# A change to a kernel

A Trainium2 kernel in raw Bass. Each change is traced through the code before it is run; then its result is given, and at the end why.

## The inputs

From the reference program:

~~~python
D_MODEL = 1024
BATCH = 1
SEQ = 1024
DEPTH = 1
HEAD_DIM = 64
D_MIX = D_MODEL
D_ATTN = D_MIX // 2
D_POOL = D_MIX // 4
D_CONV = D_MIX // 4
N_ATTN_HEADS = D_ATTN // HEAD_DIM
POOL_WINDOWS = (2, 4, 8, 16)
N_POOL_GROUPS = len(POOL_WINDOWS)
POOL_GROUP_DIM = D_POOL // N_POOL_GROUPS
N_CONV_HEADS = D_CONV // HEAD_DIM
CONV_WIDTH = 3
D_FF = 2816
Q_BLOCK = 128
RMS_EPS = 1e-6
IN_SPLITS = (D_ATTN, D_ATTN, D_ATTN, N_ATTN_HEADS, D_POOL, D_CONV, D_CONV, D_CONV)
D_IN = sum(IN_SPLITS)
kernel_name = "hymba_style_fox_pool_shortconv_macaron"
_drawn_inputs = setup_inputs
def setup_inputs(seed: int = 0) -> dict:
    key = jax.random.key(seed)
    ks = jax.random.split(key, 16)
    f32 = jnp.float32
    def nrm(k, shape, fan_in):
        return jax.random.normal(k, shape, f32) * (fan_in ** -0.5)
    def gain(k, shape):
        return 1.0 + 0.1 * jax.random.normal(k, shape, f32)
    return {
        "x": jax.random.normal(ks[0], (BATCH, SEQ, D_MODEL), f32),
        "norm_ffn1": gain(ks[1], (DEPTH, D_MODEL)),
        "w_ffn1_in": nrm(ks[2], (DEPTH, D_MODEL, 2 * D_FF), D_MODEL),
        "w_ffn1_out": nrm(ks[3], (DEPTH, D_FF, D_MODEL), D_FF),
        "norm_mix": gain(ks[4], (DEPTH, D_MODEL)),
        "w_mix_in": nrm(ks[5], (DEPTH, D_MODEL, D_IN), D_MODEL),
        "b_forget": 3.0 + 0.5 * jax.random.normal(ks[6], (DEPTH, N_ATTN_HEADS), f32),
        "w_pool": nrm(ks[7], (DEPTH, N_POOL_GROUPS, POOL_GROUP_DIM, POOL_GROUP_DIM), POOL_GROUP_DIM),
        "pool_scale": gain(ks[8], (DEPTH, D_POOL)),
        "conv_w": nrm(ks[9], (DEPTH, CONV_WIDTH, D_CONV), CONV_WIDTH),
        "w_mix_out": nrm(ks[10], (DEPTH, D_MIX, D_MODEL), D_MIX),
        "norm_ffn2": gain(ks[11], (DEPTH, D_MODEL)),
        "w_ffn2_in": nrm(ks[12], (DEPTH, D_MODEL, 2 * D_FF), D_MODEL),
        "w_ffn2_out": nrm(ks[13], (DEPTH, D_FF, D_MODEL), D_FF),
        "norm_final": gain(ks[14], (D_MODEL,)),
    }
def setup_inputs(seed=0):
    import zlib
    import numpy as np
    out = dict(_drawn_inputs(seed))
    spreads = {}
    factors = {}
    for name, (base, spread) in spreads.items():
        noise = np.random.default_rng([zlib.crc32(name.encode()), seed]).standard_normal(out[name].shape)
        drawn = base * np.exp(spread * noise) if base else spread * noise
        out[name] = __import__('jax').numpy.asarray(drawn.astype(out[name].dtype))
    for name, factor in factors.items():
        out[name] = (out[name] * factor).astype(out[name].dtype)
    return out
~~~

## The kernel

This version passes the check below. Parts that the changes do not touch are left out, as marked.

~~~python
from contextlib import ExitStack
import concourse.bass as bass
from concourse import mybir
F32 = mybir.dt.float32
F32R = mybir.dt.float32r
ALU = mybir.AluOpType
ACT = mybir.ActivationFunctionType
AX = mybir.AxisListType
P = 128
D = 1024
T = 1024
KD = D // P
NT = T // P
BANK = 512
F = 2816
PAIR = 2 * P
GROUPS = F // PAIR
TURNS = (GROUPS - 1) // 2
HEADS = 8
HD = 64
D_ATTN = HEADS * HD
COL_Q, COL_K, COL_V = 0, D_ATTN, 2 * D_ATTN
COL_F = 3 * D_ATTN
COL_POOL = COL_F + HEADS
COL_CB = COL_POOL + PAIR
COL_CC = COL_CB + PAIR
COL_CH = COL_CC + PAIR
WINDOWS = (2, 4, 8, 16)
WMAX = WINDOWS[-1]
TAPS = 3
EPS = 1e-6
SCALE = HD ** -0.5
MASKED = -1.0e30
HI, LO = 0, 1
PASSES = ((LO, HI), (HI, LO), (HI, HI))
V_NORM1, V_MIX, V_NORM2, V_FINAL = 0, KD, 2 * KD, 3 * KD
V_CONV = 4 * KD
V_PSCALE = V_CONV + 2 * TAPS
V_BFORGET = V_PSCALE + 2
V_COUNT = V_BFORGET + 1
V_ALL = V_COUNT + 2 * WMAX
(N_POOL, N_CC, N_CH, N_CB, N_OUT_POOL, N_V0, N_V1, N_OUT_CONV,
 N_Q0, N_Q1, N_K0, N_K1, N_OUT_A0, N_OUT_A1) = range(3 * GROUPS, 3 * GROUPS + 14)
N_FFN = (0, N_OUT_A1 + 1)
X_FFN1 = KD
X_MIX = X_FFN1 + KD * GROUPS
X_ATTN = X_MIX + 2 * KD
X_FFN2 = X_ATTN + KD
X_END = X_FFN2 + KD * GROUPS
X_BASE = (X_FFN1, X_FFN2)
QG = 2 * P
STEPS = HEADS * NT
TURN = 2 * NT
HEAD_GROUPS = T // QG
TURN_GROUPS = 2 * HEAD_GROUPS
FILL = 9
LOOPS = STEPS // TURN - 1
ITERATIONS = STEPS + 5
Y_SPLIT_AT = (0, 4)
PROBS = 4
KB = 1024
SBUF_START, SBUF_END = 16512, 229344
def gate_pair(g):
    return 3 * g - 1 if g else 0
def down_pair(g):
    return 3 * g + 4 if g < GROUPS - 1 else 3 * GROUPS - 1
def trunk(nc, x, w1_in, w1_out, wm_in, wm_out, w_pool, w2_in, w2_out, vectors, out):
    with ExitStack() as ctx:
        def sem(name):
            return ctx.enter_context(nc.semaphore(name))
# ... lines 71 to 77 left out
        def keep(name, shape, dt):
            size = 4
            for n in shape[1:]:
                size *= n
            offset = place[0]
            place[0] += (size + 31) // 32 * 32
            return at(offset, name, shape, dt)
# ... lines 85 to 88 left out
        ident = keep("ident", [P, P], F32)
# ... lines 90 to 93 left out
        head_mask = keep("head_mask", [P, HEADS], F32)
        ms = keep("ms", [P, NT], F32)
        root = keep("root", [P, NT], F32)
        newton = keep("newton", [P, NT], F32)
        r_col = keep("r_col", [P, NT], F32)
        sums_x = keep("sums_x", [P, NT], F32)
        stat = keep("stat", [P, 4, 2], F32)
        head_col = keep("head_col", [P, 1], F32)
        wf_raw = keep("wf_raw", [P, KD, HEADS], F32)
        a0 = place[0]
# ... lines 104 to 117 left out
        q_plain = at(a0 + 96 * KB, "q_plain", [P, 4, T], F32)
        k_plain = at(a0 + 112 * KB, "k_plain", [P, 4, T], F32)
        q_st = at(a0 + 0 * KB, "q_st", [P, 2, T], F32R)
        k_hi = at(a0 + 8 * KB, "k_hi", [P, 2, T], F32R)
        k_lo = at(a0 + 16 * KB, "k_lo", [P, 2, T], F32R)
        v_st = at(a0 + 24 * KB, "v_st", [P, 2, NT, 2 * HD], F32R)
        decay_k = at(a0 + 32 * KB, "decay_k", [P, T], F32R)
        decay_h = at(a0 + 36 * KB, "decay_h", [P, 2, T], F32R)
        decay_q = at(a0 + 44 * KB, "decay_q", [P, T], F32R)
        pt = at(a0 + 48 * KB, "pt", [P, 2, NT, QG], F32R)
        prob = at(a0 + 64 * KB, "prob", [P, PROBS, T], F32)
# ... lines 129 to 136 left out
        def row(s, quadrant):
            return tmp[32 * quadrant:32 * quadrant + HEADS, s, :]
# ... lines 139 to 144 left out
        ps = ctx.enter_context(nc.psum_tensor("ps", [P, 8, BANK], F32))
        def unit(slot):
            return ps[:, 2 * slot:2 * slot + 2, :].rearrange("p b n -> p (b n)")
        def f32(ap):
            return ap.bitcast(F32)
        def halves(b):
            return slice(HD * b, HD * b + HD), slice(HD - HD * b, P - HD * b)
        def of_pair(a, rows, h, j):
            return a[rows, bass.ds(h // 2 + j, 1), :].rearrange("p a t -> p (a t)")
        def v_of(h, j):
            return v_plain[:, :, bass.ds(HD * h + 2 * HD * j, HD)]
        def y_of(g):
            rows, _ = halves(g // HEAD_GROUPS % 2)
            q = g % HEAD_GROUPS
            return y_f[rows, q * QG:(q + 1) * QG]
        def pipeline(engine, iteration):
            for t in range(FILL):
                iteration(t, 0)
            with engine.Fori(0, LOOPS) as j:
                for t in range(FILL, FILL + TURN):
                    iteration(t, j)
            for t in range(FILL + LOOPS * TURN, ITERATIONS):
                iteration(t, 0)
        def steps_done(r, j):
            return r + 1 + TURN * j
        def groups_done(g, j):
            return g + 1 + TURN_GROUPS * j
        def heads_done(h, j, parts=1):
            return parts * (h + 1) + parts * 2 * j
        def flat(w, part):
            return w[:, part, :, :].rearrange("p a b -> p (a b)")
        x_loaded = [sem("x_loaded%d" % c) for c in range(4)]
# ... lines 177 to 185 left out
        mask_ready = sem("mask_ready")
# ... lines 187 to 233 left out
        decay_hi = sem("decay_hi")
        decay_lo = sem("decay_lo")
        decay_ready = sem("decay_ready")
        stack_hi = sem("stack_hi")
        stack_split = sem("stack_split")
        head_picked = sem("head_picked")
        decay_picked = sem("decay_picked")
        scores_ready = sem("scores_ready")
        max_found = sem("max_found")
        max_ready = sem("max_ready")
        exp_done = sem("exp_done")
        recip_ready = sem("recip_ready")
        prob_ready = sem("prob_ready")
        transposed = sem("transposed")
        pt_hi = sem("pt_hi")
        pt_split = sem("pt_split")
        pv_ready = sem("pv_ready")
        y_low = sem("y_low")
        y_summed = sem("y_summed")
        attn_y_hi = sem("attn_y_hi")
        attn_y_split = sem("attn_y_split")
# ... lines 255 to 257 left out
        UNITS = ("pool0", "pool1", "cc0", "cc1", "ch0", "ch1", "cb0", "cb1", "pm0", "pm1",
                 "v0a", "v0b", "v1a", "v1b", "f", "q0", "q1", "q2", "q3", "k0", "k1", "k2", "k3")
        SLOT = dict(zip(UNITS, (0, 1, 2, 3, 0, 1, 2, 3, 0, 1,
                                2, 3, 0, 1, 2, 3, 0, 1, 2, 3, 0, 1, 2)))
        NORM_SLOT = 3
        def done(name):
            return UNITS.index(name) + 1
        def counter(c, j):
            return lambda m, a: m * c + a + 2 * m * j
        def pair_at(base, n, j):
            return (base + n) % 2, 16 * ((base + n) // 2 + 1) + 48 * j
        block = ctx.enter_context(nc.Block())
        @block.sync
        def _(sp):
            def columns(w, col):
                return w.rearrange("(k p) f -> p k f", p=P)[:, :, bass.ds(col, PAIR)]
            def rows(w, chunk):
                return w.rearrange("(c p) d -> p c d", p=P)[:, bass.ds(chunk, 2), :]
            def load(base, n, j, src, chunks):
                slot, _ = pair_at(base, n, j)
                if base + n >= 2:
                    sp.wait_ge(weights_split, base + n - 1 + 6 * j)
                dst = raw[:, slot, :].rearrange("p (c f) -> p c f", c=chunks)
                sp.dma_start(dst, src).then_inc(raw_loaded[slot], 16)
            def swiglu(s, w_in, w_out):
                def gate_up(c, j):
                    group = counter(c, j)
                    load(N_FFN[s], gate_pair(c), j, columns(w_in, group(PAIR, 0)), KD)
                    load(N_FFN[s], gate_pair(c) + 1, j, columns(w_in, group(PAIR, F)), KD)
                def down(c, j):
                    load(N_FFN[s], down_pair(c), j, rows(w_out, counter(c, j)(2, 0)), 2)
                gate_up(0, 0)
                gate_up(1, 0)
                down(0, 0)
                with sp.Fori(0, TURNS - 1) as j:
                    for c in (1, 2):
                        gate_up(c + 1, j)
                        down(c, j)
                gate_up(GROUPS - 1, 0)
                down(GROUPS - 2, 0)
                down(GROUPS - 1, 0)
            for c in range(4):
                sp.dma_start(x_in[:, 2 * c:2 * c + 2, :],
                             x.rearrange("(c p) d -> p c d", p=P)[:, 2 * c:2 * c + 2, :])\
                    .then_inc(x_loaded[c], 16)
            swiglu(0, w1_in, w1_out)
            for n, src, chunks in (
                    (N_POOL, columns(wm_in, COL_POOL), KD), (N_CC, columns(wm_in, COL_CC), KD),
                    (N_CH, columns(wm_in, COL_CH), KD), (N_CB, columns(wm_in, COL_CB), KD),
                    (N_OUT_POOL, rows(wm_out, 4), 2),
                    (N_V0, columns(wm_in, COL_V), KD), (N_V1, columns(wm_in, COL_V + PAIR), KD),
                    (N_OUT_CONV, rows(wm_out, 6), 2),
                    (N_Q0, columns(wm_in, COL_Q), KD), (N_Q1, columns(wm_in, COL_Q + PAIR), KD),
                    (N_K0, columns(wm_in, COL_K), KD), (N_K1, columns(wm_in, COL_K + PAIR), KD),
                    (N_OUT_A0, rows(wm_out, 0), 2), (N_OUT_A1, rows(wm_out, 2), 2)):
                load(0, n, 0, src, chunks)
            swiglu(1, w2_in, w2_out)
            for c in range(NT):
                sp.wait_ge(out_ready[c % 2], c // 2 + 1)
                sp.dma_start(out[c * P:(c + 1) * P, :], x_out[:, c, :]).then_inc(out_stored, 16)
            sp.wait_ge(out_stored, 16 * NT)
        @block.gpsimd
        def _(pool):
            pool.dma_start(vec[:, :], vectors).then_inc(vec_loaded, 16)
            pool.dma_start(wf_raw[:, :, :], wm_in.rearrange("(k p) f -> p k f", p=P)
                           [:, :, COL_F:COL_F + HEADS]).then_inc(wf_loaded, 16)
            pool.memset(ones2[:, :], 1.0)
            pool.memset(tri[:, :], 0.0)
            pool.memset(ident[:, :], 0.0).then_inc(consts_cleared, 1)
            pool.wait_ge(consts_cleared, 1)
            pool.affine_select(out=ident[:, :], in_=ident[:, :], compare_op=ALU.not_equal, fill=1.0,
                               base=0, pattern=[[-1, P]], channel_multiplier=1)
            pool.affine_select(out=tri[:, :], in_=tri[:, :], compare_op=ALU.is_ge, fill=MASKED,
                               base=0, pattern=[[-1, P]], channel_multiplier=1)\
                .then_inc(consts_ready, 1)
            pool.wait_ge(r_rows_ready, 2)
            pool.memset(wp_raw[:, :, :], 0.0).then_inc(wp_cleared, 1)
            pool.wait_ge(wp_cleared, 1)
            for g in range(len(WINDOWS)):
                h = (g % 2) * HD
                pool.dma_start(wp_raw[h:h + HD, g // 2, h:h + HD], w_pool[g, :, :])\
                    .then_inc(wp_loaded, 16)
        @block.scalar
        def _(act):
            def copy(dst, src, scale=1.0):
                return act.activation(dst, src, ACT.Copy, scale=scale)
            def split_hi(w, base, n, j=0):
                slot, loaded = pair_at(base, n, j)
                act.wait_ge(raw_loaded[slot], loaded)
                copy(flat(w, HI), raw[:, slot, :]).then_inc(weights_hi, 1)
            def gain_hi(k, v):
                act.activation(xg[:, HI, k, :], xt[:, k, :], ACT.Identity,
                               scale=vec[:, v + k:v + k + 1]).then_inc(xg_hi, 1)
            def square(s, k):
                if k >= 2:
                    act.wait_ge(sumsq_added, (KD - 1) * (s - 1) + k - 1)
                act.activation(tmp[:, min(k, 1), :], xt[:, k, :], ACT.Square)\
                    .then_inc(square_ready, 1)
            def gain_and_square(s, before, v):
                for k in range(KD):
                    act.wait_ge(x_updated, before + k + 1)
                    gain_hi(k, v)
                    square(s, k)
            def root_step(s):
                act.wait_ge(ms_ready, s + 1)
                act.activation(root[:, :], ms[:, :], ACT.Sqrt).then_inc(root_ready, 1)
# ... lines 364 to 381 left out
                def split_down(c, j):
                    act.wait_ge(x_psum_ready, counter(c, j)(KD, x0))
                    split_hi(w_o, base, down_pair(c), j)
# ... lines 385 to 464 left out
            act.wait_ge(decay_summed, 1)
            copy(decay_k[0:HEADS, :], row(1, 0), 1 / SCALE).then_inc(decay_hi, 1)
            act.wait_ge(decay_hi, 1)
            copy(decay_q[64:64 + HEADS, :], f32(decay_k[0:HEADS, :]), -1.0)
            act.wait_ge(decay_lo, 1)
            copy(decay_q[96:96 + HEADS, :], f32(decay_k[32:32 + HEADS, :]), -1.0)\
                .then_inc(decay_ready, 1)
            act.wait_ge(proj_taken, done("k3"))
            def stack(h, j, i):
                b = h % 2
                own, other = halves(b)
                dst, src = ((q_st[own, b, :], of_pair(q_plain, own, h, j)),
                            (k_hi[own, b, :], of_pair(k_plain, own, h, j)),
                            (k_hi[other, b, :], of_pair(k_plain, own, h, j)),
                            (v_st[:, b, :, 0:HD], v_of(h, j)))[i]
                copy(dst, src).then_inc(stack_hi, 1)
            def iteration(t, j):
                if 2 <= t < STEPS + 2:
                    r = t - 2
                    nk, to = r % NT + 1, P * (r % 2)
                    act.wait_ge(transposed, steps_done(r, j))
                    if r % 2 == 0 and r >= 2:
                        act.wait_ge(pv_ready, groups_done(r // 2 - 1, j))
                    copy(pt[:, HI, 0:nk, to:to + P],
                         unit(2)[:, 0:nk * P].rearrange("p (k q) -> p k q", k=nk))\
                        .then_inc(pt_hi, 1)
                if t < STEPS:
                    s, n = t % 2, P * (t % NT + 1)
                    if t >= PROBS:
                        act.wait_ge(transposed, steps_done(t - PROBS, j))
                    act.wait_ge(max_ready, steps_done(t, j))
                    act.activation(prob[:, t % PROBS, 0:n], unit(s)[:, 0:n], ACT.Exp,
                                   bias=stat[:, 1, s:s + 1], scale=SCALE,
                                   accum_out=stat[:, 2, s:s + 1]).then_inc(exp_done, 1)
                if t >= TURN and t % TURN in Y_SPLIT_AT:
                    pair, half = t // TURN - 1, Y_SPLIT_AT.index(t % TURN)
                    last = HEAD_GROUPS + HEAD_GROUPS // 2 * (half + 1) - 1
                    cols = slice(half * BANK, (half + 1) * BANK)
                    act.wait_ge(y_summed, groups_done(TURN_GROUPS * pair + last, j))
                    copy(y_hi[:, bass.ds(pair + j, 1), cols].rearrange("p a t -> p (a t)"),
                         y_f[:, cols]).then_inc(attn_y_hi, 1)
                if t >= 4 and t % 2 == 0 and t // 2 - 2 < STEPS // 2:
                    g = t // 2 - 2
                    act.wait_ge(pv_ready, groups_done(g, j))
                    if g > 0 and g % TURN_GROUPS in (0, HEAD_GROUPS // 2):
                        act.wait_ge(attn_y_split, 2 * (g // TURN_GROUPS) - 1
                                    + g % TURN_GROUPS // 2 + 2 * j)
                    copy(y_of(g), ps[HD:2 * HD, 6 + g % 2, 0:QG]).then_inc(y_low, 1)
                if 3 <= t % NT < 7 and t // NT + 1 < HEADS:
                    h = t // NT + 1
                    if t % NT == 3 and h >= 2:
                        act.wait_ge(pv_ready, groups_done(HEAD_GROUPS * (h - 1) - 1, j))
                    stack(h, j, t % NT - 3)
                if t == STEPS - 6:
                    split_hi(out_w[0], 0, N_OUT_A0)
                if t == STEPS - 5:
                    act.wait_ge(stack_split, HEADS)
                    split_hi(out_w[1], 0, N_OUT_A1)
            for i in range(4):
                stack(0, 0, i)
            pipeline(act, iteration)
            split_hi(w_a, N_FFN[1], 0)
            gain_and_square(2, X_FFN2 - KD, V_NORM2)
            act.wait_ge(x_psum_ready, X_FFN2)
            split_hi(w_b, N_FFN[1], 1)
# ... lines 530 to 544 left out
        def _(dve):
            steps = [0]
            def link(ins):
                steps[0] += 1
                ins.then_inc(chain, 1)
                dve.wait_ge(chain, steps[0])
            def mul(dst, a, b):
                return dve.tensor_tensor(out=dst, in0=a, in1=b, op=ALU.mult)
            def add(dst, a, b):
                return dve.tensor_tensor(out=dst, in0=a, in1=b, op=ALU.add)
            def lo_part(dst, value, hi):
                return dve.tensor_tensor(out=dst, in0=value, in1=f32(hi), op=ALU.subtract)
            def scaled_lo(dst, value, scale, hi):
                return dve.scalar_tensor_tensor(out=dst, in0=value, scalar=scale, in1=f32(hi),
                                                op0=ALU.mult, op1=ALU.subtract)
            def split_lo(w, base, n, j=0):
                slot, _ = pair_at(base, n, j)
                dve.wait_ge(weights_hi, base + n + 1 + 6 * j)
                lo_part(flat(w, LO), raw[:, slot, :], flat(w, HI)).then_inc(weights_split, 1)
            def gain_lo(s, k, v):
                dve.wait_ge(xg_hi, KD * s + k + 1)
                scaled_lo(xg[:, LO, k, :], xt[:, k, :], vec[:, v + k:v + k + 1], xg[:, HI, k, :])\
                    .then_inc(xg_split, 1)
            def residual(k, factor, at_count, last_count, cols=slice(0, T), psum=None):
                dve.wait_ge(x_psum_ready, at_count)
                dve.wait_ge(x_updated, last_count)
                dve.scalar_tensor_tensor(out=xt[:, k, cols], in0=psum, scalar=factor,
                                         in1=xt[:, k, cols], op0=ALU.mult, op1=ALU.add)\
                    .then_inc(x_updated, 1)
            def sum_square(s, k):
                dve.wait_ge(square_ready, KD * (s - 1) + k + 1)
                if k >= 2:
                    dve.wait_ge(sumsq_added, (KD - 1) * (s - 1) + k - 1)
                add(tmp[:, 0, :], tmp[:, 0, :], tmp[:, 1, :]).then_inc(sumsq_added, 1)
# ... lines 579 to 594 left out
            def spread_rms(s):
                dve.wait_ge(r_bcast_ready, s + 1)
                dve.tensor_copy(r_rows[:, :], unit(NORM_SLOT)).then_inc(r_rows_ready, 1)
                dve.wait_ge(r_rows_ready, s + 1)
            def split_and_sum(s, v, update):
                for k in range(KD + 1):
                    if k < KD:
                        update(k)
                    if k > 0:
                        gain_lo(s, k - 1, v)
                    if k > 1:
                        sum_square(s, k - 1)
            def norm(s):
                inverse_rms(s)
                spread_rms(s)
# ... lines 610 to 629 left out
                def update(c, j, k):
                    i = counter(c, j)
                    residual(k, 0.5, i(KD, x0 + k + 1), i(KD, x0 + k + 1 - KD), psum=unit(k % 4))
                def split_gate(c, j):
                    split_lo(w_a, base, gate_pair(c), j)
                def split_up(c, j):
                    split_lo(w_b, base, gate_pair(c) + 1, j)
                def split_down(c, j):
                    split_lo(w_o, base, down_pair(c), j)
# ... lines 639 to 677 left out
            def take(name, dst):
                dve.wait_ge(proj_ready, done(name))
                return mul(dst, unit(SLOT[name]), r_rows[:, :])
            def taken_and_linked(name, ins):
                ins.then_inc(proj_taken, 1)
                dve.wait_ge(proj_taken, done(name))
            def window(dst, src, shift, rows=slice(0, P)):
                link(add(dst[rows, WMAX:], src[rows, WMAX:], src[rows, WMAX - shift:T + WMAX - shift]))
# ... lines 686 to 805 left out
            dve.wait_ge(decay_hi, 1)
            scaled_lo(decay_k[32:32 + HEADS, :], row(1, 0), 1 / SCALE, decay_k[0:HEADS, :])\
                .then_inc(decay_lo, 1)
            dve.wait_ge(mask_ready, 1)
            dve.wait_ge(decay_ready, 1)
            dve.wait_ge(proj_taken, done("k3"))
            def stack(h, j, i):
                b = h % 2
                own, other = halves(b)
                k = of_pair(k_plain, own, h, j)
                dst, value, hi = ((q_st[other, b, :], of_pair(q_plain, own, h, j), q_st[own, b, :]),
                                  (k_lo[own, b, :], k, k_hi[own, b, :]),
                                  (k_lo[other, b, :], k, k_hi[own, b, :]),
                                  (v_st[:, b, :, HD:2 * HD], v_of(h, j), v_st[:, b, :, 0:HD]))[i]
                dve.wait_ge(stack_hi, 4 * h + i + 1 + 8 * j)
                last = lo_part(dst, value, hi)
                if i == 3:
                    last.then_inc(stack_split, 1)
            def pick_head(h, j):
                if h > 0:
                    dve.wait_ge(decay_picked, heads_done(h - 1, j))
                dve.tensor_copy(head_col[:, :], head_mask[:, bass.ds(h + 2 * j, 1)])\
                    .then_inc(head_picked, 1)
            def pick_decay(h, j):
                dve.wait_ge(head_picked, heads_done(h, j))
                dve.tensor_scalar(decay_h[:, h % 2, :], f32(decay_k[:, :]), head_col[:, 0:1], None,
                                  ALU.mult).then_inc(decay_picked, 1)
            def iteration(t, j):
                if t >= 5 and t % 2 == 1 and (t - 5) // 2 < STEPS // 2:
                    g = (t - 5) // 2
                    dve.wait_ge(y_low, groups_done(g, j))
                    add(y_of(g), ps[0:HD, 6 + g % 2, 0:QG], y_of(g)).then_inc(y_summed, 1)
                if 1 <= t < STEPS + 1:
                    r = t - 1
                    s, n = r % 2, P * (r % NT + 1)
                    dve.wait_ge(exp_done, steps_done(r, j))
                    dve.reciprocal(stat[:, 3, s:s + 1], stat[:, 2, s:s + 1])\
                        .then_inc(recip_ready, 1)
                    dve.wait_ge(recip_ready, steps_done(r, j))
                    dve.tensor_scalar(prob[:, r % PROBS, 0:n], prob[:, r % PROBS, 0:n],
                                      stat[:, 3, s:s + 1], None, ALU.mult).then_inc(prob_ready, 1)
                if 2 <= t < STEPS + 2:
                    r = t - 2
                    nk, to = r % NT + 1, P * (r % 2)
                    dve.wait_ge(pt_hi, steps_done(r, j))
                    lo_part(pt[:, LO, 0:nk, to:to + P],
                            unit(2)[:, 0:nk * P].rearrange("p (k q) -> p k q", k=nk),
                            pt[:, HI, 0:nk, to:to + P]).then_inc(pt_split, 1)
                if t < STEPS:
                    s, n = t % 2, P * (t % NT + 1)
                    dve.wait_ge(scores_ready, steps_done(t, j))
                    dve.tensor_reduce(stat[:, 0, s:s + 1], unit(s)[:, 0:n], AX.X, ALU.max)\
                        .then_inc(max_found, 1)
                    dve.wait_ge(max_found, steps_done(t, j))
                    dve.tensor_scalar(stat[:, 1, s:s + 1], stat[:, 0, s:s + 1], -SCALE, None,
                                      ALU.mult).then_inc(max_ready, 1)
                if t // NT + 1 < HEADS:
                    h = t // NT + 1
                    if t % NT == 1:
                        pick_head(h, j)
                    if t % NT == 2:
                        pick_decay(h, j)
                    if 3 <= t % NT < 7:
                        stack(h, j, t % NT - 3)
                if t >= TURN and t % TURN in Y_SPLIT_AT:
                    pair, half = t // TURN - 1, Y_SPLIT_AT.index(t % TURN)
                    cols = slice(half * BANK, (half + 1) * BANK)
                    at_pair = bass.ds(pair + j, 1)
                    dve.wait_ge(attn_y_hi, 2 * pair + half + 1 + 2 * j)
                    lo_part(y_lo[:, at_pair, cols].rearrange("p a t -> p (a t)"), y_f[:, cols],
                            y_hi[:, at_pair, cols].rearrange("p a t -> p (a t)"))\
                        .then_inc(attn_y_split, 1)
                if t == STEPS - 6:
                    split_lo(out_w[0], 0, N_OUT_A0)
                if t == STEPS - 5:
                    split_lo(out_w[1], 0, N_OUT_A1)
            for i in range(4):
                stack(0, 0, i)
            pick_head(0, 0)
            pick_decay(0, 0)
            pipeline(dve, iteration)
            split_lo(w_a, N_FFN[1], 0)
            split_and_sum(2, V_NORM2, lambda k: residual(k, 1.0, X_ATTN + k + 1, X_ATTN + k + 1 - KD,
# ... lines 889 to 905 left out
        def _(pe):
# ... lines 907 to 1066 left out
            def attention_output(k, chunks):
                for half in range(2):
                    cols = slice(half * BANK, (half + 1) * BANK)
                    for q in chunks:
                        for a, b in PASSES:
                            last = pe.matmul(ps[:, 2 * (k % 4) + half, :],
                                             out_w[q // 2][:, a, q % 2, k * P:(k + 1) * P],
                                             (y_hi, y_lo)[b][:, q, cols],
                                             start=(q == 0 and (a, b) == PASSES[0]),
                                             stop=(q == 3 and (a, b) == PASSES[-1]))
                return last
            def iteration(t, j):
                if t >= 4 and t % 2 == 0 and (t - 4) // 2 < STEPS // 2:
                    g = (t - 4) // 2
                    b, q = g // HEAD_GROUPS % 2, g % HEAD_GROUPS
                    pe.wait_ge(pt_split, steps_done(2 * g + 1, j))
                    if g >= 2:
                        pe.wait_ge(y_summed, groups_done(g - 2, j))
                    chunks = 2 * q + 2
                    for c in range(chunks):
                        start = max(0, c * P - q * QG)
                        for part in (LO, HI):
                            last = pe.matmul(ps[:, 6 + g % 2, start:QG], v_st[:, b, c, :],
                                             pt[:, part, c, start:QG],
                                             start=(c == 0 and part == LO),
                                             stop=(c == chunks - 1 and part == HI))
                    last.then_inc(pv_ready, 1)
                if 2 <= t < STEPS + 2:
                    r = t - 2
                    pe.wait_ge(prob_ready, steps_done(r, j))
                    if r >= 1:
                        pe.wait_ge(pt_split, steps_done(r - 1, j))
                    for c in range(r % NT + 1):
                        last = pe.transpose(unit(2)[:, c * P:(c + 1) * P],
                                            prob[:, r % PROBS, c * P:(c + 1) * P], ident[:, :])
                    last.then_inc(transposed, 1)
                if t < STEPS:
                    h, qb, s = t // NT, t % NT, t % 2
                    b, n = h % 2, P * (qb + 1)
                    if qb == 0:
                        pe.wait_ge(decay_picked, heads_done(h, j))
                        pe.wait_ge(stack_split, heads_done(h, j))
                    if t >= 2:
                        pe.wait_ge(exp_done, steps_done(t - 2, j))
                    queries = slice(qb * P, (qb + 1) * P)
                    for bank in range((n + BANK - 1) // BANK):
                        keys = slice(bank * BANK, min(n, (bank + 1) * BANK))
                        diagonal = keys.stop == n
                        dst = unit(s)[:, keys]
                        pe.matmul(dst, q_st[:, b, queries], k_lo[:, b, keys],
                                  start=True, stop=False)
                        pe.matmul(dst, q_st[:, b, queries], k_hi[:, b, keys],
                                  start=False, stop=False)
                        pe.matmul(dst, decay_q[:, queries], decay_h[:, b, keys],
                                  start=False, stop=not diagonal)
                    pe.matmul(unit(s)[:, queries], ident_r[:, :], causal_r[:, :],
                              start=False, stop=True).then_inc(scores_ready, 1)
                if t == STEPS + 1:
                    pe.wait_ge(weights_split, N_OUT_A1 + 1)
                    pe.wait_ge(attn_y_split, 6)
                    pe.wait_ge(exp_done, STEPS)
                    attention_output(0, range(3))
                if t == STEPS + 2:
                    attention_output(1, range(3))
                    attention_output(2, range(3))
            pipeline(pe, iteration)
            pe.wait_ge(attn_y_split, 8)
            for k in range(KD):
                if k == 3:
                    pe.wait_ge(y_summed, STEPS // 2)
                if k >= 4:
                    pe.wait_ge(x_updated, X_ATTN + k - 3)
                attention_output(k, range(3, 4) if k < 3 else range(4)).then_inc(x_psum_ready, 1)
            swiglu(1)
            sum_rows(3)
# ... lines 1142 to 1151 left out
def kernel(**inputs):
# ... lines 1153 to 1155 left out
    def chunked(a):
        return np.ascontiguousarray(np.asarray(a).reshape(-1, P).T)
# ... lines 1158 to 1178 left out
    args = [nc.dram_tensor(n, a.shape, mybir.dt.from_np(a.dtype), kind="ExternalInput").ap()
            for n, a in arrays.items()]
    out = nc.dram_tensor("out_x", (T, D), F32, kind="ExternalOutput").ap()
# ... lines 1182 to 1185 left out
~~~

## The check

Each version is built for the chip and then run in the instruction-level simulator with its race detector on. The run must end, and the outputs must be finite and agree with the reference within bounds. A version can fail by a data race, a semaphore race, a deadlock, NaN or inf, wrong values, a read of memory that it has not written, or a refusal by the build. The simulator fills memory that was never written with NaN and refuses most reads of bytes that still belong to an earlier tile.

## Change 1, to the kernel above

~~~diff
--- before.py
+++ after.py
@@ -48,15 +48,16 @@
 X_FFN2 = X_ATTN + KD
 X_END = X_FFN2 + KD * GROUPS
 X_BASE = (X_FFN1, X_FFN2)
+LAG = 3
 QG = 2 * P
 STEPS = HEADS * NT
 TURN = 2 * NT
 HEAD_GROUPS = T // QG
 TURN_GROUPS = 2 * HEAD_GROUPS
-FILL = 9
+FILL = 11
 LOOPS = STEPS // TURN - 1
-ITERATIONS = STEPS + 5
-Y_SPLIT_AT = (0, 4)
+ITERATIONS = STEPS + 7
+Y_HI_AT, Y_LO_AT = (1, 5), (2, 6)
 PROBS = 4
 KB = 1024
 SBUF_START, SBUF_END = 16512, 229344
@@ -97,7 +98,10 @@
         newton = keep("newton", [P, NT], F32)
         r_col = keep("r_col", [P, NT], F32)
         sums_x = keep("sums_x", [P, NT], F32)
-        stat = keep("stat", [P, 4, 2], F32)
+        row_max = keep("row_max", [P, 2], F32)
+        exp_bias = keep("exp_bias", [P, 2], F32)
+        exp_sum = keep("exp_sum", [P, PROBS], F32)
+        exp_inv = keep("exp_inv", [P, PROBS], F32)
         head_col = keep("head_col", [P, 1], F32)
         wf_raw = keep("wf_raw", [P, KD, HEADS], F32)
         a0 = place[0]
@@ -165,6 +169,19 @@
                     iteration(t, j)
             for t in range(FILL + LOOPS * TURN, ITERATIONS):
                 iteration(t, 0)
+        def blocks(t, offset):
+            h, rest = divmod(t - offset, NT)
+            return h + 1 if rest == 0 and 0 <= h + 1 < HEADS else None
+        def banks_done(r, j, bank=1):
+            count = [min(i, 4) + 2 * max(i - 4, 0) for i in range(NT + 1)]
+            return (r // NT * count[NT] + (count[r % NT] + 1 if bank == 0 else count[r % NT + 1])
+                    + 2 * count[NT] * j)
+        def pt_banks(r):
+            nk = r % NT + 1
+            return [(0, slice(0, min(nk, 4)))] + ([(1, slice(4, nk))] if nk > 4 else [])
+        def chunks_in_psum(keys):
+            return unit(2)[:, keys.start * P:keys.stop * P]\
+                .rearrange("p (k q) -> p k q", k=keys.stop - keys.start)
         def steps_done(r, j):
             return r + 1 + TURN * j
         def groups_done(g, j):
@@ -234,15 +251,21 @@
         decay_hi = sem("decay_hi")
         decay_lo = sem("decay_lo")
         decay_ready = sem("decay_ready")
-        stack_hi = sem("stack_hi")
-        stack_split = sem("stack_split")
+        key_hi = sem("key_hi")
+        query_hi = sem("query_hi")
+        value_hi = sem("value_hi")
+        key_lo = sem("key_lo")
+        query_split = sem("query_split")
+        value_split = sem("value_split")
+        key_doubled = sem("key_doubled")
+        key_stacked = sem("key_stacked")
         head_picked = sem("head_picked")
         decay_picked = sem("decay_picked")
         scores_ready = sem("scores_ready")
         max_found = sem("max_found")
         max_ready = sem("max_ready")
         exp_done = sem("exp_done")
-        recip_ready = sem("recip_ready")
+        inverted = sem("inverted")
         prob_ready = sem("prob_ready")
         transposed = sem("transposed")
         pt_hi = sem("pt_hi")
@@ -337,6 +360,25 @@
                 h = (g % 2) * HD
                 pool.dma_start(wp_raw[h:h + HD, g // 2, h:h + HD], w_pool[g, :, :])\
                     .then_inc(wp_loaded, 16)
+            pool.wait_ge(mask_ready, 1)
+            pool.wait_ge(decay_ready, 1)
+            for h in range(HEADS):
+                b = h % 2
+                own, other = halves(b)
+                if h > 0:
+                    pool.wait_ge(key_stacked, h)
+                pool.tensor_copy(head_col[:, :], head_mask[:, h:h + 1]).then_inc(head_picked, 1)
+                pool.wait_ge(head_picked, h + 1)
+                if h >= 2:
+                    pool.wait_ge(scores_ready, NT * (h - 1))
+                pool.tensor_scalar(decay_h[:, b, :], f32(decay_k[:, :]), head_col[:, 0:1], None,
+                                   ALU.mult).then_inc(decay_picked, 1)
+                pool.wait_ge(decay_picked, h + 1)
+                pool.wait_ge(key_hi, h + 1)
+                pool.tensor_copy(k_hi[other, b, :], f32(k_hi[own, b, :])).then_inc(key_doubled, 1)
+                pool.wait_ge(key_doubled, h + 1)
+                pool.wait_ge(key_lo, h + 1)
+                pool.tensor_copy(k_lo[other, b, :], f32(k_lo[own, b, :])).then_inc(key_stacked, 1)
         @block.scalar
         def _(act):
             def copy(dst, src, scale=1.0):
@@ -470,59 +512,62 @@
             copy(decay_q[96:96 + HEADS, :], f32(decay_k[32:32 + HEADS, :]), -1.0)\
                 .then_inc(decay_ready, 1)
             act.wait_ge(proj_taken, done("k3"))
-            def stack(h, j, i):
-                b = h % 2
-                own, other = halves(b)
-                dst, src = ((q_st[own, b, :], of_pair(q_plain, own, h, j)),
-                            (k_hi[own, b, :], of_pair(k_plain, own, h, j)),
-                            (k_hi[other, b, :], of_pair(k_plain, own, h, j)),
-                            (v_st[:, b, :, 0:HD], v_of(h, j)))[i]
-                copy(dst, src).then_inc(stack_hi, 1)
+            def keys(h, j):
+                own, _ = halves(h % 2)
+                if h >= 2:
+                    act.wait_ge(pv_ready, groups_done(HEAD_GROUPS * (h - 1) - 1, j))
+                copy(k_hi[own, h % 2, :], of_pair(k_plain, own, h, j)).then_inc(key_hi, 1)
+            def queries(h, j):
+                own, _ = halves(h % 2)
+                copy(q_st[own, h % 2, :], of_pair(q_plain, own, h, j)).then_inc(query_hi, 1)
+            def values(h, j):
+                copy(v_st[:, h % 2, :, 0:HD], v_of(h, j)).then_inc(value_hi, 1)
             def iteration(t, j):
-                if 2 <= t < STEPS + 2:
-                    r = t - 2
-                    nk, to = r % NT + 1, P * (r % 2)
+                if LAG <= t < STEPS + LAG:
+                    r = t - LAG
+                    to = P * (r % 2)
                     act.wait_ge(transposed, steps_done(r, j))
                     if r % 2 == 0 and r >= 2:
                         act.wait_ge(pv_ready, groups_done(r // 2 - 1, j))
-                    copy(pt[:, HI, 0:nk, to:to + P],
-                         unit(2)[:, 0:nk * P].rearrange("p (k q) -> p k q", k=nk))\
-                        .then_inc(pt_hi, 1)
+                    for _, part in pt_banks(r):
+                        copy(pt[:, HI, part, to:to + P], chunks_in_psum(part)).then_inc(pt_hi, 1)
+                if t >= 5 and t % 2 == 1 and (t - 5) // 2 < STEPS // 2:
+                    g = (t - 5) // 2
+                    act.wait_ge(pv_ready, groups_done(g, j))
+                    if g > 0 and g % TURN_GROUPS in (0, HEAD_GROUPS // 2):
+                        before = 2 * (g // TURN_GROUPS) - 1 + g % TURN_GROUPS // 2
+                        if before > 0:
+                            act.wait_ge(attn_y_split, before + 2 * j)
+                    copy(y_of(g), ps[HD:2 * HD, 6 + g % 2, 0:QG]).then_inc(y_low, 1)
                 if t < STEPS:
                     s, n = t % 2, P * (t % NT + 1)
                     if t >= PROBS:
                         act.wait_ge(transposed, steps_done(t - PROBS, j))
                     act.wait_ge(max_ready, steps_done(t, j))
                     act.activation(prob[:, t % PROBS, 0:n], unit(s)[:, 0:n], ACT.Exp,
-                                   bias=stat[:, 1, s:s + 1], scale=SCALE,
-                                   accum_out=stat[:, 2, s:s + 1]).then_inc(exp_done, 1)
-                if t >= TURN and t % TURN in Y_SPLIT_AT:
-                    pair, half = t // TURN - 1, Y_SPLIT_AT.index(t % TURN)
+                                   bias=exp_bias[:, s:s + 1], scale=SCALE,
+                                   accum_out=exp_sum[:, t % PROBS:t % PROBS + 1])\
+                        .then_inc(exp_done, 1)
+                if t >= TURN and t % TURN in Y_HI_AT:
+                    pair, half = t // TURN - 1, Y_HI_AT.index(t % TURN)
                     last = HEAD_GROUPS + HEAD_GROUPS // 2 * (half + 1) - 1
                     cols = slice(half * BANK, (half + 1) * BANK)
                     act.wait_ge(y_summed, groups_done(TURN_GROUPS * pair + last, j))
                     copy(y_hi[:, bass.ds(pair + j, 1), cols].rearrange("p a t -> p (a t)"),
                          y_f[:, cols]).then_inc(attn_y_hi, 1)
-                if t >= 4 and t % 2 == 0 and t // 2 - 2 < STEPS // 2:
-                    g = t // 2 - 2
-                    act.wait_ge(pv_ready, groups_done(g, j))
-                    if g > 0 and g % TURN_GROUPS in (0, HEAD_GROUPS // 2):
-                        act.wait_ge(attn_y_split, 2 * (g // TURN_GROUPS) - 1
-                                    + g % TURN_GROUPS // 2 + 2 * j)
-                    copy(y_of(g), ps[HD:2 * HD, 6 + g % 2, 0:QG]).then_inc(y_low, 1)
-                if 3 <= t % NT < 7 and t // NT + 1 < HEADS:
-                    h = t // NT + 1
-                    if t % NT == 3 and h >= 2:
-                        act.wait_ge(pv_ready, groups_done(HEAD_GROUPS * (h - 1) - 1, j))
-                    stack(h, j, t % NT - 3)
-                if t == STEPS - 6:
+                for offset, stage in ((4, keys), (5, queries), (NT, values)):
+                    h = blocks(t, offset)
+                    if h is not None:
+                        stage(h, j)
+                if t == STEPS - 5:
                     split_hi(out_w[0], 0, N_OUT_A0)
-                if t == STEPS - 5:
-                    act.wait_ge(stack_split, HEADS)
+                if t == STEPS - 4:
+                    act.wait_ge(value_split, HEADS)
                     split_hi(out_w[1], 0, N_OUT_A1)
-            for i in range(4):
-                stack(0, 0, i)
+            keys(0, 0)
+            queries(0, 0)
             pipeline(act, iteration)
+            act.wait_ge(transposed, STEPS)
             split_hi(w_a, N_FFN[1], 0)
             gain_and_square(2, X_FFN2 - KD, V_NORM2)
             act.wait_ge(x_psum_ready, X_FFN2)
@@ -806,83 +851,68 @@
             dve.wait_ge(decay_hi, 1)
             scaled_lo(decay_k[32:32 + HEADS, :], row(1, 0), 1 / SCALE, decay_k[0:HEADS, :])\
                 .then_inc(decay_lo, 1)
-            dve.wait_ge(mask_ready, 1)
-            dve.wait_ge(decay_ready, 1)
             dve.wait_ge(proj_taken, done("k3"))
-            def stack(h, j, i):
-                b = h % 2
-                own, other = halves(b)
-                k = of_pair(k_plain, own, h, j)
-                dst, value, hi = ((q_st[other, b, :], of_pair(q_plain, own, h, j), q_st[own, b, :]),
-                                  (k_lo[own, b, :], k, k_hi[own, b, :]),
-                                  (k_lo[other, b, :], k, k_hi[own, b, :]),
-                                  (v_st[:, b, :, HD:2 * HD], v_of(h, j), v_st[:, b, :, 0:HD]))[i]
-                dve.wait_ge(stack_hi, 4 * h + i + 1 + 8 * j)
-                last = lo_part(dst, value, hi)
-                if i == 3:
-                    last.then_inc(stack_split, 1)
-            def pick_head(h, j):
-                if h > 0:
-                    dve.wait_ge(decay_picked, heads_done(h - 1, j))
-                dve.tensor_copy(head_col[:, :], head_mask[:, bass.ds(h + 2 * j, 1)])\
-                    .then_inc(head_picked, 1)
-            def pick_decay(h, j):
-                dve.wait_ge(head_picked, heads_done(h, j))
-                dve.tensor_scalar(decay_h[:, h % 2, :], f32(decay_k[:, :]), head_col[:, 0:1], None,
-                                  ALU.mult).then_inc(decay_picked, 1)
+            def keys(h, j):
+                own, _ = halves(h % 2)
+                dve.wait_ge(key_hi, heads_done(h, j))
+                lo_part(k_lo[own, h % 2, :], of_pair(k_plain, own, h, j), k_hi[own, h % 2, :])\
+                    .then_inc(key_lo, 1)
+            def queries(h, j):
+                own, other = halves(h % 2)
+                dve.wait_ge(query_hi, heads_done(h, j))
+                lo_part(q_st[other, h % 2, :], of_pair(q_plain, own, h, j), q_st[own, h % 2, :])\
+                    .then_inc(query_split, 1)
+            def values(h, j):
+                dve.wait_ge(value_hi, heads_done(h, j))
+                lo_part(v_st[:, h % 2, :, HD:2 * HD], v_of(h, j), v_st[:, h % 2, :, 0:HD])\
+                    .then_inc(value_split, 1)
             def iteration(t, j):
-                if t >= 5 and t % 2 == 1 and (t - 5) // 2 < STEPS // 2:
-                    g = (t - 5) // 2
+                if t >= 6 and t % 2 == 0 and (t - 6) // 2 < STEPS // 2:
+                    g = (t - 6) // 2
                     dve.wait_ge(y_low, groups_done(g, j))
                     add(y_of(g), ps[0:HD, 6 + g % 2, 0:QG], y_of(g)).then_inc(y_summed, 1)
+                if LAG <= t < STEPS + LAG:
+                    r = t - LAG
+                    to = P * (r % 2)
+                    for bank, part in pt_banks(r):
+                        dve.wait_ge(pt_hi, banks_done(r, j, bank))
+                        lo_part(pt[:, LO, part, to:to + P], chunks_in_psum(part),
+                                pt[:, HI, part, to:to + P]).then_inc(pt_split, 1)
                 if 1 <= t < STEPS + 1:
                     r = t - 1
-                    s, n = r % 2, P * (r % NT + 1)
+                    i = r % PROBS
                     dve.wait_ge(exp_done, steps_done(r, j))
-                    dve.reciprocal(stat[:, 3, s:s + 1], stat[:, 2, s:s + 1])\
-                        .then_inc(recip_ready, 1)
-                    dve.wait_ge(recip_ready, steps_done(r, j))
-                    dve.tensor_scalar(prob[:, r % PROBS, 0:n], prob[:, r % PROBS, 0:n],
-                                      stat[:, 3, s:s + 1], None, ALU.mult).then_inc(prob_ready, 1)
-                if 2 <= t < STEPS + 2:
-                    r = t - 2
-                    nk, to = r % NT + 1, P * (r % 2)
-                    dve.wait_ge(pt_hi, steps_done(r, j))
-                    lo_part(pt[:, LO, 0:nk, to:to + P],
-                            unit(2)[:, 0:nk * P].rearrange("p (k q) -> p k q", k=nk),
-                            pt[:, HI, 0:nk, to:to + P]).then_inc(pt_split, 1)
+                    dve.reciprocal(exp_inv[:, i:i + 1], exp_sum[:, i:i + 1]).then_inc(inverted, 1)
+                    dve.wait_ge(inverted, steps_done(r, j))
+                    probs = prob[:, i, 0:P * (r % NT + 1)]
+                    dve.tensor_scalar(probs, probs, exp_inv[:, i:i + 1], None, ALU.mult)\
+                        .then_inc(prob_ready, 1)
                 if t < STEPS:
                     s, n = t % 2, P * (t % NT + 1)
                     dve.wait_ge(scores_ready, steps_done(t, j))
-                    dve.tensor_reduce(stat[:, 0, s:s + 1], unit(s)[:, 0:n], AX.X, ALU.max)\
+                    dve.tensor_reduce(row_max[:, s:s + 1], unit(s)[:, 0:n], AX.X, ALU.max)\
                         .then_inc(max_found, 1)
                     dve.wait_ge(max_found, steps_done(t, j))
-                    dve.tensor_scalar(stat[:, 1, s:s + 1], stat[:, 0, s:s + 1], -SCALE, None,
+                    dve.tensor_scalar(exp_bias[:, s:s + 1], row_max[:, s:s + 1], -SCALE, None,
                                       ALU.mult).then_inc(max_ready, 1)
-                if t // NT + 1 < HEADS:
-                    h = t // NT + 1
-                    if t % NT == 1:
-                        pick_head(h, j)
-                    if t % NT == 2:
-                        pick_decay(h, j)
-                    if 3 <= t % NT < 7:
-                        stack(h, j, t % NT - 3)
-                if t >= TURN and t % TURN in Y_SPLIT_AT:
-                    pair, half = t // TURN - 1, Y_SPLIT_AT.index(t % TURN)
+                for offset, stage in ((5, keys), (6, queries), (NT + 1, values)):
+                    h = blocks(t, offset)
+                    if h is not None:
+                        stage(h, j)
+                if t >= TURN and t % TURN in Y_LO_AT:
+                    pair, half = t // TURN - 1, Y_LO_AT.index(t % TURN)
                     cols = slice(half * BANK, (half + 1) * BANK)
                     at_pair = bass.ds(pair + j, 1)
                     dve.wait_ge(attn_y_hi, 2 * pair + half + 1 + 2 * j)
                     lo_part(y_lo[:, at_pair, cols].rearrange("p a t -> p (a t)"), y_f[:, cols],
                             y_hi[:, at_pair, cols].rearrange("p a t -> p (a t)"))\
                         .then_inc(attn_y_split, 1)
-                if t == STEPS - 6:
+                if t == STEPS - 4:
                     split_lo(out_w[0], 0, N_OUT_A0)
-                if t == STEPS - 5:
+                if t == STEPS - 3:
                     split_lo(out_w[1], 0, N_OUT_A1)
-            for i in range(4):
-                stack(0, 0, i)
-            pick_head(0, 0)
-            pick_decay(0, 0)
+            keys(0, 0)
+            queries(0, 0)
             pipeline(dve, iteration)
             split_lo(w_a, N_FFN[1], 0)
             split_and_sum(2, V_NORM2, lambda k: residual(k, 1.0, X_ATTN + k + 1, X_ATTN + k + 1 - KD,
@@ -1076,10 +1106,12 @@
                                              stop=(q == 3 and (a, b) == PASSES[-1]))
                 return last
             def iteration(t, j):
-                if t >= 4 and t % 2 == 0 and (t - 4) // 2 < STEPS // 2:
-                    g = (t - 4) // 2
+                if t >= 5 and t % 2 == 1 and (t - 5) // 2 < STEPS // 2:
+                    g = (t - 5) // 2
                     b, q = g // HEAD_GROUPS % 2, g % HEAD_GROUPS
-                    pe.wait_ge(pt_split, steps_done(2 * g + 1, j))
+                    if q == 0:
+                        pe.wait_ge(value_split, heads_done(g // HEAD_GROUPS, j))
+                    pe.wait_ge(pt_split, banks_done(2 * g + 1, j))
                     if g >= 2:
                         pe.wait_ge(y_summed, groups_done(g - 2, j))
                     chunks = 2 * q + 2
@@ -1091,21 +1123,23 @@
                                              start=(c == 0 and part == LO),
                                              stop=(c == chunks - 1 and part == HI))
                     last.then_inc(pv_ready, 1)
-                if 2 <= t < STEPS + 2:
-                    r = t - 2
+                if LAG <= t < STEPS + LAG:
+                    r = t - LAG
                     pe.wait_ge(prob_ready, steps_done(r, j))
-                    if r >= 1:
-                        pe.wait_ge(pt_split, steps_done(r - 1, j))
-                    for c in range(r % NT + 1):
-                        last = pe.transpose(unit(2)[:, c * P:(c + 1) * P],
-                                            prob[:, r % PROBS, c * P:(c + 1) * P], ident[:, :])
+                    for bank, part in pt_banks(r):
+                        if r >= 1:
+                            pe.wait_ge(pt_split, banks_done(r - 1, j, bank))
+                        for c in range(part.start, part.stop):
+                            last = pe.transpose(unit(2)[:, c * P:(c + 1) * P],
+                                                prob[:, r % PROBS, c * P:(c + 1) * P], ident[:, :])
                     last.then_inc(transposed, 1)
                 if t < STEPS:
                     h, qb, s = t // NT, t % NT, t % 2
                     b, n = h % 2, P * (qb + 1)
                     if qb == 0:
                         pe.wait_ge(decay_picked, heads_done(h, j))
-                        pe.wait_ge(stack_split, heads_done(h, j))
+                        pe.wait_ge(query_split, heads_done(h, j))
+                        pe.wait_ge(key_stacked, heads_done(h, j))
                     if t >= 2:
                         pe.wait_ge(exp_done, steps_done(t - 2, j))
                     queries = slice(qb * P, (qb + 1) * P)
@@ -1121,12 +1155,12 @@
                                   start=False, stop=not diagonal)
                     pe.matmul(unit(s)[:, queries], ident_r[:, :], causal_r[:, :],
                               start=False, stop=True).then_inc(scores_ready, 1)
-                if t == STEPS + 1:
+                if t == STEPS + LAG - 1:
                     pe.wait_ge(weights_split, N_OUT_A1 + 1)
                     pe.wait_ge(attn_y_split, 6)
                     pe.wait_ge(exp_done, STEPS)
                     attention_output(0, range(3))
-                if t == STEPS + 2:
+                if t == STEPS + LAG:
                     attention_output(1, range(3))
                     attention_output(2, range(3))
             pipeline(pe, iteration)
~~~

### Trace

1. The diff, hunk by hunk.
- Constants: `LAG = 3`, `FILL` 9 to 11, `ITERATIONS` 69 to 71, `Y_HI_AT`/`Y_LO_AT` for `Y_SPLIT_AT`.
- SBUF: `stat` becomes `row_max`, `exp_bias` (two columns each), `exp_sum`, `exp_inv` (four each).
- Helpers: `blocks`, `banks_done`, `pt_banks`, `chunks_in_psum`.
- Semaphores: `stack_hi`/`stack_split` become eight; `recip_ready` becomes `inverted`.
- gpsimd: picks `head_col` and `decay_h`, and copies the other half of `k_hi` and `k_lo`.
- scalar: separate `keys`, `queries`, `values`; transpose evacuation at r=t-3 in bank parts; `y_low` on odd t; later `out_w` splits; a `transposed` wait after the pipeline.
- vector: the matching low parts; picks and the waits on `mask_ready` and `decay_ready` removed.
- tensor: PV at odd t, transposes per bank at r=t-3, new waits, output head start at t=66 and 67.

2. Loop coverage. `LOOPS`=3, so t=0..10, then body t=11..26 for j=0..2 (real 11..58), then 59..70. Scalar `blocks(t,4)` gives h=1 at t=4, h=2,3 at 12,20, and with j=2 h=6,7 at 44,52; at 60 it gives None. `blocks(t,5)` fires at 5,13,21. `blocks(t,8)` at t=0 is divmod(-8,8)=(-1,0), hence h=0; then 8,16,24, the last real one being 56 for h=7. Vector offsets 5, 6, 9 give 5/13/21, 6/14/22 and 1/9/17/25. Each head occurs exactly once, heads 0's keys and queries before the pipeline. Last y steps are 65,69 (high) and 66,70 (low), all below 71.

3. `banks_done`: count = 0,1,2,3,4,6,8,10,12. For r=4: bank 0 gives 4+1=5, bank 1 gives 6. r=7 gives 11 and 12; r=8 bank 0 gives 13. The increments are one per part, 12 per head, and the term 24j matches two heads. For a one-bank step r=3 with bank=1 the result is 4, its total. All agree with the `.then_inc` sites.

4. Can the PE overwrite bank 4 or 5 while it is still read? PE r waits `pt_split` at `banks_done(r - 1, j, bank)`; the vector part waited `pt_hi` for the same part, so the scalar read is also over. For r=12 (nk=5) bank 5 was last used at r=7; `banks_done(11)`=16 exceeds r=7's 12. Scalar reading bank 5 while vector reads bank 4, or PE writing bank 4 while vector reads bank 5, touch different banks. By the Trainium skill's page on PSUM, collisions are per bank and quadrant. No collision.

5. `pt`: r even, r>=2, waits `pv_ready` for group r/2-1, which read the whole `pt`. PV g waits `pt_split` at `banks_done(2g+1)`; g=0 needs 2, produced by vector at t=4, before PE t=5. Bank 6+g%2: PV g waits `y_summed` g-2 (vector t=2g+2, earlier than 2g+5). Vector's add waits `y_low`. Closed by those waits.

6. Deadlock by iteration order at t=21. PE: PV 8 needs `pt_split` of r=17 (vector t=20), `value_split`>=3 (vector t=17), `y_summed` of 6 (vector t=18). Transposes r=18 need `prob_ready` 18 (vector t=19). Scores need `exp_done` 19. Scalar then evacuates r=18, does `y_low` 8 with `attn_y_split`>=1 (vector t=18), then exp 21 on vector's `max_ready` 21. Vector first does r=18's low part, reciprocal 20, then the reduction; its needs are scalar's earlier work and, for the reduction, PE's scores. No cycle.
At t=0: PE waits `key_stacked`>=1, which needs Pool, which needs `key_hi` and `key_lo` from the calls before the pipeline. Open.

7. `y_f` reuse: g=8 at scalar t=21 overwrites columns 0:256; `before`=1, met by t=18. g=10 at t=25 needs 2, met by vector t=22. g=2 gives before=0 and is skipped, correctly, since nothing is split yet. High half 0 at t=17 waits `y_summed`>=6 (vector t=16); half 1 at 21 waits 8 (vector t=20). In the tail g=31 is at t=67 and its sum at 68, high at 69, low at 70.

8. New small buffers. `exp_sum[t%4]` is rewritten after `transposed` t-4, which needed `prob_ready` and hence the reciprocal of t-4. `exp_bias[s]` is rewritten at t after vector waited `exp_done` t-1, beyond the reader t-2. `exp_inv[i]` is rewritten after `exp_done` r, which implies `transposed` r-4 and so the multiply. `prob` has the same guard. Growth is 96 bytes (32 replaced by four 32-byte slots); the other sizes are left out, so no total can be formed.

9. Pool block, h=2: `key_stacked`>=2, then `head_col`; `scores_ready`>=8 means head 0's scores have finished with `decay_h[:,0]`, `k_hi[:,0]`, `k_lo[:,0]`. Is `head_col` overwritten early? `decay_picked` h was awaited before. Writer and reader are ordered by `head_picked`, so the skill's warning that consecutive Pool instructions are no barrier between cores is met. The copy sources are own halves, written by scalar and vector and awaited by `key_hi` and `key_lo`.
Next overwrite of `k_hi[own,b]` by scalar at h+2 waits `pv_ready` of head h's last group, after PE's `key_stacked` wait. Vector's `k_lo[own]` follows `key_hi`. Slots are safe.

10. Legality: the copies go from partitions 0:64 to 64:128 or back on gpsimd, SBUF only, no PSUM. The skill warns of Pool instructions reading partitions another core wrote, and states no ban on differing starts; it does not settle this operand pair outright, so a small risk stays. Outputs keep the F32R type through a write, and the values are already rounded, so copying preserves them.

11. Removed waits. `decay_h` at a0+36 KB is now written by Pool with no `proj_taken` wait. Could the projections still use those bytes? Pool waits `decay_ready`, which needs `decay_lo` from vector. Between that `scaled_lo` and vector's `proj_taken` wait for k3 no take stands, so the k3 take, with its `proj_ready` wait, precedes `decay_lo` in vector's strict FIFO. PE's projections are therefore over. `decay_q` reaches PE through `decay_picked`; `head_mask` reaches Pool through `mask_ready`. The fill of the other rows of `decay_k` and the occupants of that region are in lines left out.
PE's first score write to banks 0 and 1 waits `query_split`, which follows vector's `proj_taken` wait.

12. `q_st`, `v_st`: queries h=2 at t=13 and values h=2 at 16 come after the `pv_ready`>=4 wait at t=12, when head 0's PV (g=3, PE t=11) is complete. PE's PV for g=4 needs `value_split`>=2, from t=9. Nothing reads V earlier.

13. Tail. `out_w[0]` high at 59: exp 59's `max_ready` wait puts it after vector's t=57 values, the last reader of the plain arrays. `out_w[1]` at 60 waits `value_split`>=8. Low parts at 60 and 61 precede PE t=66, whose `attn_y_split`>=6 is met at t=54. `attention_output(0)` uses banks 0,1 after `exp_done` 64. At t=67 PV 31 first waits all of `pt_split` for r=63, so banks 4,5 are free for k=2. k=3 waits `y_summed` 32. The new scalar wait on `transposed` is already met at t=66.

14. Weighing. No certain fault emerged. The riskiest new access is Pool's early `decay_h` write together with its half-to-half copies; the first closes on `pool.wait_ge(decay_ready, 1)`, the second on the `key_hi`, `key_lo` and `scores_ready` waits. Unseen layout and the gpsimd operand rule leave some doubt. The forecast is a pass.

Verdict before the run: it passes the check (chance of passing: 82 in 100).

### Result

The version passed the check.

## Why change 1 passed

A near version failed with a data race:

~~~text
RaceCondition: Serialization hazard (Pool instruction with Q7 core 4 writing SBUF partitions 64-79 then Pool instruction with Q7 core 0 writing SBUF partitions 64-79): the earlier instruction is Pool instruction #19 and engine Pool is only synchronized with Pool instructions through #18 when the current instruction issues; two Q7 cores both reading, or both writing, the same 16 SBUF partitions at the same time can corrupt data and hang the Pool engine (seen on trn2 hardware). Make the Pool engine wait for the earlier instruction's completion before it issues the current one.
Earlier instruction:
[cut]
~~~

From that version to this one (the hunks that bear on the fault; 3 others are left out):

~~~diff
--- before.py
+++ after.py
@@ -360,41 +361,23 @@
                 pool.dma_start(wp_raw[h:h + HD, g // 2, h:h + HD], w_pool[g, :, :])\
                     .then_inc(wp_loaded, 16)
-            def pick_head(h, j):
-                if h > 0:
-                    pool.wait_ge(decay_picked, heads_done(h - 1, j))
-                pool.tensor_copy(head_col[:, :], head_mask[:, bass.ds(h + 2 * j, 1)])\
-                    .then_inc(head_picked, 1)
-            def pick_decay(h, j):
-                pool.wait_ge(head_picked, heads_done(h, j))
-                pool.tensor_scalar(decay_h[:, h % 2, :], f32(decay_k[:, :]), head_col[:, 0:1], None,
-                                   ALU.mult).then_inc(decay_picked, 1)
-            def second_hi(h, j):
-                own, other = halves(h % 2)
-                pool.wait_ge(key_hi, heads_done(h, j))
-                pool.tensor_copy(k_hi[other, h % 2, :], f32(k_hi[own, h % 2, :]))
-            def second_lo(h, j):
-                own, other = halves(h % 2)
-                pool.wait_ge(key_lo, heads_done(h, j))
-                pool.tensor_copy(k_lo[other, h % 2, :], f32(k_lo[own, h % 2, :]))\
-                    .then_inc(key_stacked, 1)
-            def iteration(t, j):
-                if t < STEPS:
-                    n = P * (t % NT + 1)
-                    probs = prob[:, t % PROBS, 0:n]
-                    pool.wait_ge(inverted, steps_done(t, j))
-                    pool.tensor_scalar(probs, probs, exp_inv[:, t % PROBS:t % PROBS + 1], None,
-                                       ALU.mult).then_inc(prob_ready, 1)
-                for offset, stage in ((3, pick_head), (4, pick_decay), (5, second_hi),
-                                      (6, second_lo)):
-                    h = blocks(t, offset)
-                    if h is not None:
-                        stage(h, j)
             pool.wait_ge(mask_ready, 1)
             pool.wait_ge(decay_ready, 1)
-            pick_head(0, 0)
-            pick_decay(0, 0)
-            second_hi(0, 0)
-            second_lo(0, 0)
-            pipeline(pool, iteration)
+            for h in range(HEADS):
+                b = h % 2
+                own, other = halves(b)
+                if h > 0:
+                    pool.wait_ge(key_stacked, h)
+                pool.tensor_copy(head_col[:, :], head_mask[:, h:h + 1]).then_inc(head_picked, 1)
+                pool.wait_ge(head_picked, h + 1)
+                if h >= 2:
+                    pool.wait_ge(scores_ready, NT * (h - 1))
+                pool.tensor_scalar(decay_h[:, b, :], f32(decay_k[:, :]), head_col[:, 0:1], None,
+                                   ALU.mult).then_inc(decay_picked, 1)
+                pool.wait_ge(decay_picked, h + 1)
+                pool.wait_ge(key_hi, h + 1)
+                pool.tensor_copy(k_hi[other, b, :], f32(k_hi[own, b, :])).then_inc(key_doubled, 1)
+                pool.wait_ge(key_doubled, h + 1)
+                pool.wait_ge(key_lo, h + 1)
+                pool.tensor_copy(k_lo[other, b, :], f32(k_lo[own, b, :])).then_inc(key_stacked, 1)
         @block.scalar
         def _(act):
@@ -901,4 +884,8 @@
                     dve.wait_ge(exp_done, steps_done(r, j))
                     dve.reciprocal(exp_inv[:, i:i + 1], exp_sum[:, i:i + 1]).then_inc(inverted, 1)
+                    dve.wait_ge(inverted, steps_done(r, j))
+                    probs = prob[:, i, 0:P * (r % NT + 1)]
+                    dve.tensor_scalar(probs, probs, exp_inv[:, i:i + 1], None, ALU.mult)\
+                        .then_inc(prob_ready, 1)
                 if t < STEPS:
                     s, n = t % 2, P * (t % NT + 1)
~~~

The riskiest place is Pool's step from a 128-partition instruction to a half-height copy. For h=0, `decay_h[:, b, :]` starts at partition 0, so Q7 core 4 writes partitions 64-79. `k_hi[other, b, :]` then starts at partition 64, so core 0 writes those same partitions, in a different buffer.

The rule comes from the near version's message: two cores must not both read or both write the same 16 partitions at once, so Pool must wait for the earlier instruction's completion before issuing the next. `pool.wait_ge(decay_picked, h + 1)`, standing before the copy, provides this. In the near version `second_hi` waited only for `key_hi`, which comes from the scalar engine. The pair is likely `pick_decay(0, 0)` and `second_hi(0, 0)`; the listing of the earlier instruction is cut.

The return to start 0 is covered by `pool.wait_ge(key_stacked, h)`. The two copies of one head use the same starts and so the same core map; `key_doubled` orders them as well. Moving the `probs` multiply to the vector engine removes another full-height Pool instruction that could precede `second_hi` with no completion wait. That pairing was not run in isolation.

The trace in hindsight. The forecast was right, but the deciding hazard was only partly reached. Step 9 noted the `head_picked` and `decay_picked` waits, yet used them only for `head_col` and for stale reads across cores. Step 14 is false where it says the copies close on "the `key_hi`, `key_lo` and `scores_ready` waits": none of these waits for the preceding Pool write at h=0, and `decay_picked` does. Step 5 is false in "which read the whole `pt`": a group reads `2 * q + 2` chunks, so group 0 reads 2 of 8. The guard still holds.

Step 6 left Pool's start "Open"; the pass settles it in the simulator. It also settles there step 10's doubt about copies between halves and the unseen layout doubts of steps 8 and 11, not for the chip.

To carry over. When work moves to Pool and consecutive instructions use operands with different start partitions, map each operand's Q7 cores from its own start, and check that Pool waits for the earlier instruction's completion even when the buffers differ.
